# A change to a kernel

A Trainium2 kernel in Tile. Each change is traced through the code before it is run; then its result is given, and at the end why.

## The inputs

From the reference program:

~~~python
D_MODEL = 1024
BATCH = 1
SEQ = 256
DEPTH = 1
N_META = 16
HEAD_DIM = 64
ATTN_HEADS = (D_MODEL // 2) // HEAD_DIM
KV_HEADS = 2
GQA_GROUP = ATTN_HEADS // KV_HEADS
ATTN_WIDTH = ATTN_HEADS * HEAD_DIM
KV_WIDTH = KV_HEADS * HEAD_DIM
LRU_WIDTH = D_MODEL // 2
LRU_BLOCKS = 8
LRU_BLOCK = LRU_WIDTH // LRU_BLOCKS
LRU_C = 8.0
CONV_WIDTH = 4
WINDOW = 128
BLOCK = 128
PAD = BLOCK - N_META
MIX_WIDTH = ATTN_WIDTH + LRU_WIDTH
IN_WIDTH = ATTN_WIDTH + 2 * KV_WIDTH + 2 * LRU_WIDTH
D_FF = 4 * D_MODEL
EPS = 1e-6
NEG = -1e30
HEAD_DIM_2 = 128
N_HEADS_MOBA = 8
N_HEADS_GDN = 8
MOBA_WIDTH = N_HEADS_MOBA * HEAD_DIM_2
GDN_WIDTH = N_HEADS_GDN * HEAD_DIM_2
MOBA_BLOCK = 256
MOBA_TOPK = 3
MOBA_Q_CHUNK = 32
GDN_CHUNK = 64
ROPE_THETA = 10000.0
D_FF_2 = -(-8 * D_MODEL // (3 * 256)) * 256
PLE_DIM = 256
IN_SIZES = (MOBA_WIDTH, MOBA_WIDTH, MOBA_WIDTH, 3 * GDN_WIDTH, GDN_WIDTH,
            N_HEADS_GDN, N_HEADS_GDN, D_MODEL, D_MODEL)
IN_WIDTH_2 = int(sum(IN_SIZES))
def setup_inputs(seed=0):
    out = dict(first_inputs(seed))
    for name, value in second_inputs(seed + 1).items():
        if name != "x":
            out[name + "_2"] = value
    return out
def setup_inputs(seed=0):
    import zlib
    import numpy as np
    out = dict(_drawn_inputs(seed))
    spreads = {}
    factors = {'b_a': 30.738, 'b_x': 8.0, 'attn_sinks': 8.0}
    for name, (base, spread) in spreads.items():
        noise = np.random.default_rng([zlib.crc32(name.encode()), seed]).standard_normal(out[name].shape)
        drawn = base * np.exp(spread * noise) if base else spread * noise
        out[name] = __import__('jax').numpy.asarray(drawn.astype(out[name].dtype))
    for name, factor in factors.items():
        out[name] = (out[name] * factor).astype(out[name].dtype)
    return out
~~~

## The kernel

This version passes the check below. Parts that the changes do not touch are left out, as marked.

~~~python
from contextlib import ExitStack
import numpy as np
import concourse.bass as bass
from concourse import mybir
from concourse._compat import with_exitstack
F32 = mybir.dt.float32
F32R = mybir.dt.float32r
BF16 = mybir.dt.bfloat16
AF = mybir.ActivationFunctionType
ALU = mybir.AluOpType
AX = mybir.AxisListType
PSUM = bass.MemoryType.PSUM
P = 128
D = 1024
KD = D // P
T = 256
NM = 16
GW = 544
TM = T + NM
EPS = 1e-6
NEG = -1e30
NW, NR, NG = 9, 4, 36
TAILS = [5, 5, 5, 5]
HOP, AHEAD, SLACK, LEAD, URGENT = 0.2, 1.2, 0.0, 1.6, 2
ADD, SUB, MUL, MAX = ALU.add, ALU.subtract, ALU.mult, ALU.max
CST = {}
# ... lines 27 to 31 left out
NCST = _off
VEC = {}
_off = 0
for _n, _w in (("conv_w", 16), ("conv_b", 4), ("b_a", 4), ("b_x", 4), ("lam", 4), ("conv2", 96), ("gdn", 1)):
    VEC[_n] = (_off, _w)
    _off += _w
NVEC = _off
ROWS = {"g_pre_mix": 0, "g_post_mix": 1, "g_pre_ffn": 2, "g_post_ffn": 3, "ln_pre_mix": 4,
        "ln_post_mix": 5, "ln_pre_ffn": 6, "ln_post_ffn": 7, "ln_ple": 8}
WARM = 30
DHI, DCP = 0.0, 1.0
FIRST = "x0 x1 x2 x3 k0 k1 q0 q1 y0 y1"
MIXED = "01234567"
ORDER = "0 ga 1 2 3 pa z gb"
SAME = dict(act=0.1, dve=0.12, pool=0.1, pe=0.0, dma=0.0)
class Clock:
    def __init__(self):
        self.now = dict.fromkeys(("act", "dve", "pool", "pe", "dma"), 0.0)
        self.done, self.read, self.by = {}, {}, {}
        self.bank, self.user = {}, {}
    def of(self, *tiles):
        return max((self.done.get(t.tensor.name, 0.0) for t in tiles), default=0.0)
# ... lines 54 to 72 left out
def parts_of(x):
    n = x.tensor.name
    if not n.startswith("uT"):
        return [n]
    dims = [d[1] for d in x.ap[1:]]
    (k, c), m = divmod(x.offset, TM), dims[0] if len(dims) > 1 else 1
    return [f"{n}.{i}.{j}" for i in range(k // 4, (k + m - 1) // 4 + 1) for j in range(c // P, (c + dims[-1] - 1) // P + 1)]
class Timed:
    def __init__(self, clock, eng, name):
        self.clock, self.eng, self.name = clock, eng, name
# ... lines 83 to 117 left out
def griffin_then_moba_gdn_kernel(ctx: ExitStack, tc, a, out):
    nc = tc.nc
    clk = Clock()
    act, dve, pool, pe, dma = (Timed(clk, e, n) for e, n in (
        (nc.scalar, "act"), (nc.vector, "dve"), (nc.gpsimd, "pool"), (nc.tensor, "pe"), (nc.sync, "dma")))
    cp = ctx.enter_context(tc.tile_pool(name="cp", bufs=1))
    wp = ctx.enter_context(tc.tile_pool(name="wp", bufs=NW))
    hp = ctx.enter_context(tc.tile_pool(name="hp", bufs=1))
    pp = ctx.enter_context(tc.tile_pool(name="pp", bufs=8, space=PSUM))
    dp = ctx.enter_context(tc.tile_pool(name="dp", bufs=1, space=bass.MemoryType.DRAM))
    ctx.enter_context(tc.manual_schedule())
    def pt():
        t = pp.tile([P, 512], F32, tag="ps", name="ps")
        clk.bank[t.tensor.name] = 0.0
        return t
    def gt(n=512, dt=F32, nm="g"):
        return hp.tile([P, GW], dt, tag="g", name=nm, bufs=NG)[:, :n]
    def gr(nm="gr"):
        return [gt(dt=F32R, nm=nm) for _ in range(2)]
    def small(nm, shape, bufs=1):
        return hp.tile(list(shape), F32, tag=nm, name=nm, bufs=bufs)
    def a3(ap, n):
        return ap.rearrange("p (a b) -> p a b", a=n)
    def bc4(ap, n=4):
        return ap.unsqueeze(1).to_broadcast([P, n, ap.shape[1]])
    def bcr(ap, n, w=P):
        return ap.unsqueeze(2).to_broadcast([P, n, w])
    def blk(j):
        return slice(j * P, (j + 1) * P)
    def sub(tiles, k):
        if isinstance(tiles, list) and (k // 2 >= len(tiles) or tiles[k // 2] is None):
            return None
        return [x[:, (k % 2) * T:(k % 2 + 1) * T] for x in tiles[k // 2]]
    def mm(o, l, r, start=True, stop=True):
        pe.matmul(o, lhsT=l, rhs=r, start=start, stop=stop)
    def mm3(o, l, r, start, stop):
        mm(o, l[0], r[0], start, False)
        mm(o, l[0], r[1], False, False)
        mm(o, l[1], r[0], False, stop)
    def start_of(eng, src):
        return max(clk.now[eng], clk.of(src))
    def copy(dst, src):
        on_dve = start_of("dve", src) + (DCP if src.tensor.name in clk.bank else DHI)
        if on_dve < start_of("act", src):
            dve.tensor_copy(dst, src)
        else:
            act.activation(dst, src, AF.Copy)
    def hilo(src, hi, lo, eng=None):
        copy(hi, src)
        (eng or dve).tensor_tensor(lo, src, hi.bitcast(F32), op=SUB)
    def tr4(src):
        ps = pt()
        for j in range(4):
            pe.transpose(ps[:, blk(j)], src[:, blk(j)], ident)
        return ps
    ident = cp.tile([P, P], F32, name="ident")
    cst = cp.tile([P, NCST], F32, name="cst")
    vec = cp.tile([P, NVEC], F32, name="vec")
    bcv = cp.tile([P, 24], F32, name="bcv")
    mhalf = cp.tile([P, 8], F32, name="mhalf")
    ones = cp.tile([P, 1], F32, name="ones")
    def C(n, i=0, w=None):
        o, full = CST[n]
        return cst[:, o + i:o + i + (full if w is None else w)]
    def V(n, i, w=1):
        o, _ = VEC[n]
        return vec[:, o + i:o + i + w]
    jobs, posts, sides = [], [], []
    END = object()
    pos = dict(dma=0, prep=0, base=0, use=0, free=0)
    flat, raws, wts, half, extras, lows = [], {}, {}, [], {}, []
    def job(srcs, fn):
        jobs.append((srcs, fn))
    def weight_dma():
        i = pos["dma"]
        if i < len(flat):
            raws[i] = wp.tile([P, D], F32, tag="raw", name="raw", bufs=NR)
            clk.now["dma"] = max([clk.now["dma"]] + lows[i - NR:i - NR + 1] * (i >= NR))
            dma.dma_start(raws[i], flat[i])
            pos["dma"] += 1
            if i in extras:
                extras[i]()
    def split(i, j, src, hi, lo):
        hilo(src, hi, lo, pool if i < 2 and (i, j) != (0, 1) else dve)
    def prep():
        i = pos["prep"]
        if not half:
            assert i < pos["free"] + NW
            while pos["dma"] <= i:
                weight_dma()
            half[:] = [wp.tile([P, D], F32R, tag=n, name=n) for n in ("whi", "wlo")]
            split(i, 0, *[x[:, 0:512] for x in [raws[i]] + half])
            return
        split(i, 1, *[x[:, 512:D] for x in [raws.pop(i)] + half])
        lows.append(clk.of(half[1]))
        wts[i] = tuple(half)
        half.clear()
        pos["prep"] += 1
        while pos["dma"] < min(len(flat), pos["prep"] + NR):
            weight_dma()
    def arrival():
        return clk.of(raws[pos["prep"]]) if pos["prep"] in raws else 1e9
    def prefetch():
        while pos["prep"] < min(len(flat), pos["free"] + NW) and (
                pos["prep"] < pos["use"] + URGENT or
                max(clk.now["act"], clk.now["dve"], arrival()) < clk.now["pe"] + AHEAD):
            prep()
    def weight(j):
        i = pos["base"] + j
        pos["use"] = max(pos["use"], i + 1)
        while pos["prep"] <= i:
            prep()
        return wts[i]
    def free(j):
        pos["free"] = pos["base"] + j
        for i in [i for i in wts if i < pos["free"]]:
            del wts[i]
    def advance(s):
        y = next(s[1], END)
        if y is END:
            sides.remove(s)
        else:
            s[0] = () if y is None else y if isinstance(y, (tuple, list)) else (y,)
        return y is not END and y is not None
    def side(g, first=False):
        s = [(), g]
        sides.insert(0 if first else len(sides), s)
        advance(s)
    def tick(weights=True):
        for fn in posts[:]:
            posts.remove(fn)
            fn()
        for s in sides[:]:
            while s in sides and clk.of(*s[0]) + HOP <= clk.now["pe"] + (LEAD if isinstance(s[0], Soon) else SLACK):
                if not advance(s):
                    break
        if weights:
            prefetch()
    def idle():
        for fn in posts[:]:
            posts.remove(fn)
            fn()
        for s in [s for s in sides if not s[0]]:
            advance(s)
        todo = [s for s in sides if s[0]]
        if todo:
            s = min(todo, key=lambda s: clk.of(*s[0]))
            clk.now["pe"] = max(clk.now["pe"], clk.of(*s[0]) + HOP)
            advance(s)
        prefetch()
    def run():
        for srcs, _ in jobs:
            flat.extend(srcs)
        for srcs, fn in jobs:
            if pos["base"]:
                tick()
            fn()
            free(len(srcs))
            pos["base"] += len(srcs)
        while posts or sides:
            idle()
    def kview(w, n):
        return [[x[:, i * (D // n):(i + 1) * (D // n)] for i in range(n)] for x in w]
    def gain(n, scale=None, eng=dma):
        t = [gt(nm="gain") for _ in range(2)]
        for j in range(2):
            eng.dma_start(t[j], a["rows"][ROWS[n], j * 512:(j + 1) * 512].partition_broadcast(P))
            if scale is not None:
                pool.tensor_scalar(t[j], t[j], scale, None, op0=MUL)
        return t
    def pow_mhalf(dst, ss, scale, eps, eng):
        r, c = ss.shape
        ms = small("ms", (P, 8), 8)
        eng.tensor_scalar(ms[:r, :c], ss, scale, eps, op0=MUL, op1=ADD)
        pool.tensor_tensor(dst, ms[:r, :c], mhalf[:r, :c], op=ALU.pow)
    def sq_half(ss, j, src):
        r = src.shape[0]
        junk = hp.tile([P, 512], BF16, tag="junk", name="junk", bufs=2)
        act.activation(junk[:r], src, AF.Square, scale=1.0 / 32, accum_out=ss[:r, j:j + 1])
    def rstd(ss, r, eps):
        ms = small("ms", (P, 8), 8)
        dve.scalar_tensor_tensor(ms[:r, 0:1], in0=ss[:r, 0:1], scalar=eps, in1=ss[:r, 1:2], op0=ADD, op1=ADD)
        pool.tensor_tensor(ms[:r, 1:2], ms[:r, 0:1], mhalf[:r, 0:1], op=ALU.pow)
        return ms[:r, 1:2]
    def norm_of(hv, eps=EPS):
        ss = small("ss", (P, 2), 8)
        for j in range(2):
            sq_half(ss, j, hv[j])
        return rstd(ss, hv[0].shape[0], eps)
    def now(g):
        for _ in g:
            pass
    def u_T(us, dst, col):
        r = us[0].shape[0]
        for j in range(2):
            yield us[j]
            ps = a3(pt(), 4)
            for k in range(4):
                pe.transpose(ps[:, k, :r], us[j][:, blk(k)], ident[:r, :r])
            hilo(ps[:, :, :r], dst[0][:, 4 * j:4 * j + 4, col:col + r], dst[1][:, 4 * j:4 * j + 4, col:col + r])
    def uT_tiles():
        return [hp.tile([P, KD, TM], F32R, tag=f"uT{i}", name=f"uT{i}") for i in range(2)]
    def ws_pair(src, rhs, post):
        st = {}
        def fn(m):
            if m == 0:
                st["ps"] = pt()
            w = kview(weight(0), KD)
            for k in range(KD):
                mm3(st["ps"][:, m * T:(m + 1) * T], [x[k] for x in w], when(lambda: rhs(k)), k == 0, k == KD - 1)
                if k % 2:
                    tick()
            if m == 1:
                posts.append(lambda: post(st["ps"]))
        for m in range(2):
            job([src[m]], lambda m=m: fn(m))
    def ws_one(src, rhs, n, post):
        def fn():
            ps = pt()
            w = kview(weight(0), KD)
            for k in range(KD):
                mm3(ps[:, :n], [x[k] for x in w], rhs()(k), k == 0, k == KD - 1)
                if k % 2:
                    tick()
            posts.append(lambda: post(ps))
        job([src], fn)
    def tok_mm(ps, t, kk, w, u, cols=slice(0, 512)):
        w = kview(w, 2)
        for k in range(2):
            mm3(ps[t][:, 0:cols.stop - cols.start], [x[:, 2 * kk + k, blk(t)] for x in u], [x[k][:, cols] for x in w],
                kk == 0 and k == 0, kk == 3 and k == 1)
            tick()
    def tok_split(groups, after=None, cut=()):
# ... lines 351 to 353 left out
            def part(g, t, ks):
                u = U.get("next") or U["u"]
                for kk in ks:
                    c = 0
                    for x, n in zip(ps[g][t], widths[g]):
                        cols = slice(c, c + n)
                        tok_mm({t: x}, t, kk, weight(4 * g + kk), u, cols)
                        if kk == 3:
                            posts.append(lambda x=x, cols=cols: groups[g][1]({t: x}, t, *([cols] if cut else [])))
                        c += n
# ... lines 364 to 379 left out
    def when(u):
        while u() is None:
            idle()
        return u()
    def ko1(acc, w, u, j, t, first, last):
        mm3(acc[t][j], [x[:, blk(t)] for x in u], [x[j] for x in w], first, last)
    def ko(acc, src, u, first):
        def fn():
            if first:
                acc[:] = [[pt(), pt()] for t in range(2)]
            w = kview(weight(0), 2)
            for t in range(2):
                for j in range(2):
                    ko1(acc, w, when(u), j, t, first, False)
                    tick()
        job([src], fn)
    ready = {}
    tails = list(TAILS)
    def ko_tail(acc, srcs, us, chain):
# ... lines 399 to 412 left out
        job(list(srcs), fn)
    def chain_norm(g1, hv, eps, g2, dst, raw_T=False):
        def chain(acc, t, fin):
            ss = small("ss", (P, 2), 8)
# ... lines 417 to 424 left out
            yield Soon([ss])
            rs = rstd(ss, P, eps)
            yield Soon([rs])
            s2 = small("ss", (P, 2), 8)
            for j in range(2):
                dve.scalar_tensor_tensor(hv[t][j], in0=m[j], scalar=rs, in1=hv[t][j], op0=MUL, op1=ADD)
                if not raw_T:
                    sq_half(s2, j, hv[t][j])
            us = hv[t]
            if not raw_T:
                yield Soon([s2])
                rs = rstd(s2, P, EPS)
                us = []
                yield Soon([rs])
                for j in range(2):
                    us.append(gt(nm="u"))
                    dve.scalar_tensor_tensor(us[j], in0=hv[t][j], scalar=rs, in1=g2[j], op0=MUL, op1=MUL)
            yield from u_T(us, dst(), t * P)
            ready[t] = True
        return chain
    def softplus(dst, src, n):
        e = small("sp_e", (P, 16))[:, :n]
        act.activation(e, src, AF.Abs)
        act.activation(e, e, AF.Exp, scale=-1.0)
        s = small("sp_s", (P, 16))[:, :n]
        dve.tensor_scalar(s, e, 2.0, None, op0=ADD)
        dve.reciprocal(s, s)
        pool.tensor_tensor(s, s, e, op=MUL)
        s2 = small("sp_s2", (P, 16))[:, :n]
        pool.tensor_tensor(s2, s, s, op=MUL)
        p = small("sp_p", (P, 16))[:, :n]
        pool.tensor_scalar(p, s2, 2.0 / 19, None, op0=MUL)
        for c in (17, 15, 13, 11, 9, 7, 5, 3, 1):
            pool.tensor_scalar(p, p, 2.0 / c, None, op0=ADD)
            pool.tensor_tensor(p, p, s if c == 1 else s2, op=MUL)
        pool.tensor_scalar(s, src, 0.0, None, op0=MAX)
        pool.tensor_tensor(dst, s, p, op=ADD)
    def softmax4(parts, scale, sink, norm):
        mx = small("s_m", (P, 4), 4)
        sm = small("s_r", (P, 8), 4)
        for i, (s, src, mask, red) in enumerate(parts):
            dve.scalar_tensor_tensor(s, in0=src, scalar=scale, in1=mask, op0=MUL, op1=ADD)
            for x, (c0, c1) in red:
                dve.tensor_reduce(mx[:, c0:c1], x, axis=AX.X, op=MAX)
        if sink is not None:
            dve.tensor_tensor(a3(mx, 2), a3(mx, 2), sink, op=MAX)
        dve.tensor_scalar(mx, mx, -1.0, None, op0=MUL)
        yield mx
        for k, x in enumerate(norm):
            act.activation(x, x, AF.Exp, bias=mx[:, k:k + 1], accum_out=sm[:, k:k + 1])
        if sink is not None:
            dve.tensor_tensor(a3(mx, 2), a3(mx, 2), sink, op=ADD)
            act.activation(sm[:, 4:8], mx, AF.Exp)
        yield sm
        if sink is not None:
            dve.tensor_tensor(sm[:, 0:4], sm[:, 0:4], sm[:, 4:8], op=ADD)
        dve.reciprocal(sm[:, 0:4], sm[:, 0:4])
        for k, x in enumerate(norm):
            dve.tensor_scalar(x, x, sm[:, k:k + 1], None, op0=MUL)
        yield norm
    hh = [hp.tile([P, D], F32, name=f"h{t}") for t in range(2)]
    h = [[x[:, 0:512], x[:, 512:1024]] for x in hh]
    e_d = dp.tile([P, 2048], F32, name="e_d")
    praw = gt()
    wab = [gt() for i in range(2)]
    U = {}
    G = {}
    xmt = wp.tile([P, D], F32, tag="whi", name="xmt")
    xm = [xmt[:NM, j * 512:(j + 1) * 512] for j in range(2)]
    warm = gt(P, nm="warm")
    gc = small("gc", (P, KD))
    xT = [gt(GW, nm="xT") for _ in range(4)]
    dve.memset(warm, 1.0)
    dve.memset(mhalf, -0.5)
    dve.memset(ones, 1.0)
    hb, nl, spl, c4 = (small(n, (P, w)) for n, w in (("hb", 8), ("nl", 4), ("spl", 4), ("c4", 8)))
    def lru_consts():
        dve.tensor_scalar(hb, V("b_a", 0, 8), 0.5, None, op0=MUL)
        dve.tensor_scalar(nl, V("lam", 0, 4), -1.0, None, op0=MUL)
        softplus(spl, nl, 4)
        pool.tensor_scalar(c4[:, 0:4], spl, -4.0, None, op0=MUL)
        pool.tensor_scalar(c4[:, 4:8], spl, 4.0, None, op0=MUL)
    def vec_dma():
        dma.dma_start(vec, a["vec"])
    def attn_dma():
        dma.dma_start(bcv, a["bc"].partition_broadcast(P))
        dma.dma_start(cst[:, :400], a["cst"][:, :400])
    def cst_dma():
        dma.dma_start(cst[:, 400:], a["cst"][:, 400:])
    extras.update({4: lambda: dma.dma_start(wab[0], a["wab"][0]), 5: lambda: dma.dma_start(wab[1], a["wab"][1]),
                   7: attn_dma, 6: lambda: dma.dma_start(praw, a["pT"]), 20: cst_dma})
    pT = []
    S1 = dict(q=[], kv=[], mix=[None] * 8, att={}, lru=[], conv=[])
    def start():
        u = U["u"] = uT_tiles()
        def x_dma(i):
            dma.dma_start(xT[i], a["xT"][:, i * GW:(i + 1) * GW])
        def x_prep(k):
            x, g = xT[k // 2][:, (k % 2) * TM:(k % 2 + 1) * TM], gc[:, k:k + 1]
            act.activation(u[0][:, k, :], x, AF.Copy, scale=g)
            dve.scalar_tensor_tensor(u[1][:, k, :], in0=x, scalar=g, in1=u[0][:, k, :].bitcast(F32), op0=MUL, op1=SUB)
        act.dma_start(gc, a["gc"])
        x_dma(0)
        weight_dma()
        for i in (1, 2, 3):
            x_dma(i)
        weight_dma()
        dma.dma_start(xmt[:NM], a["meta"])
        dma.dma_start(ident, a["ident"])
        dma.dma_start(hh[0], a["x"][0:P, :])
        weight_dma()
        dma.dma_start(hh[1], a["x"][P:T, :])
        vec_dma()
        weight_dma()
        ps = pt()
        for _ in range(WARM):
            mm(ps[:, 0:P], warm, warm)
        x_prep(0)
        x_prep(1)
        prep()
        x_prep(2)
        x_prep(3)
        prep()
        for k in range(4, 8):
            x_prep(k)
        side(rms())
    def rms():
        dg = gt(TM, nm="dg")
        rows = ((xm, 0, NM), (h[0], NM, P), (h[1], NM + P, P))
        sq = []
        for hv, c, r in rows:
            yield hv
            sq.append(small("ss", (P, 2), 8))
            for j in range(2):
                sq_half(sq[-1], j, hv[j])
            yield sq[-1], ident
            rs = rstd(sq[-1], r, EPS)
            dve.tensor_scalar(dg[:r, c:c + r], ident[:r, :r], rs, None, op0=MUL)
        yield dg
        ps = pt()
        for c, r in ((NM, P), (NM + P, P), (0, NM)):
            mm(ps[:, c:c + r], warm[:r, :], dg[:r, c:c + r])
        rB = gt(TM, nm="rB")
        copy(rB, ps[:, :TM])
        S1["rB"] = rB
        yield vec
        lru_consts()
        yield praw
        pT[:] = gr()
        hilo(praw, *pT)
    job([], start)
    def scaled_by(ps, n, go):
        def g_():
            while "rB" not in S1:
                yield
            yield S1["rB"]
            x = gt(n)
            if n == TM:
                dve.tensor_tensor(x, ps[:, :TM], S1["rB"], op=MUL)
            else:
                dve.tensor_tensor(a3(x, 2), a3(ps, 2), S1["rB"][:, NM:].unsqueeze(1).to_broadcast([P, 2, T]), op=MUL)
            go(x)
        side(g_())
    def ple():
        accs = [[pt(), pt()] for t in range(2)]
# ... lines 590 to 595 left out
        def spill():
            for t in range(2):
                for j in range(2):
                    yield accs[t][j]
                    ev = gt(nm="ev")
                    copy(ev, accs[t][j])
                    k = 2 * t + j
                    dma.dma_start(e_d[:, k * 512:(k + 1) * 512], ev)
        side(spill())
    w1 = a["w1in"]
    def uc(c0, n):
        return lambda k: [x[:, k, c0:c0 + n] for x in U["u"]]
    def kv_post(c, ps):
        def go(t):
            S1["kv"].append(t)
            if c == 1:
                side(v_tok(t))
        scaled_by(ps, TM, go)
    def v_tok(vT):
        yield vT
        ps = pt()
        pe.transpose(ps[:NM, 0:P], vT[:, 0:NM], ident)
        for t in range(2):
            pe.transpose(ps[:, blk(1 + t)], vT[:, NM + t * P:NM + (t + 1) * P], ident)
        vtok = S1["vtok"] = a3(gt(3 * P), 3)
        dve.tensor_copy(vtok[:NM, 0, :], ps[:NM, 0:P])
        dve.tensor_copy(vtok[:, 1:3, :], a3(ps[:, P:3 * P], 2))
    def attn(j):
        qt, kT = S1["q"][j], S1["kv"][0]
        yield qt, kT
        pss = [pt(), pt()]
        for t in range(2):
            for b in range(2):
                r = slice(64 * b, 64 * b + 64)
                c, c0 = (slice(0, 144), 0) if t == 0 else (slice(144, 400), NM)
                mm(pss[b][:, c], qt[r, blk(t)], kT[r, c0:c0 + c.stop - c.start])
        sink = bcv[:, j:j + 5:4].unsqueeze(2).to_broadcast([P, 2, 2])
        s = [gt(400), gt(400)]
        pr = [s[b][:, c] for b in range(2) for c in (slice(0, 144), slice(144, 400))]
        yield from softmax4([(s[b], pss[b][:, 0:400], C("mask_a", 0, 400),
                              [(pr[2 * b + t], (2 * b + t, 2 * b + t + 1)) for t in range(2)]) for b in range(2)],
                            0.125, sink, pr)
        ps = [pt(), pt()]
        pT_ = [gt(), gt()]
        for b in range(2):
            p0, p1 = pr[2 * b:2 * b + 2]
            pe.transpose(ps[0][:, blk(b)], p0[:, NM:144], ident)
            pe.transpose(ps[0][:NM, blk(2 + b)], p0[:, 0:NM], ident)
            for kt in range(2):
                pe.transpose(ps[1][:, blk(2 * b + kt)], p1[:, blk(kt)], ident)
        copy(pT_[0][:, 0:T], ps[0][:, 0:T])
        copy(pT_[0][:NM, T:], ps[0][:NM, T:])
        copy(pT_[1], ps[1])
        while "vtok" not in S1:
            yield
        vtok = S1["vtok"]
        yield [vtok] + pT_
        po = pt()
        for b in range(2):
            r = slice(64 * b, 64 * b + 64)
            def pv(i, k, n=P):
                return pT_[i][:n, blk(k)]
            mm(po[r, 0:P], vtok[:NM, 0, r], pv(0, 2 + b, NM), True, False)
            mm(po[r, 0:P], vtok[:, 1, r], pv(0, b), False, True)
            mm(po[r, P:T], vtok[:, 1, r], pv(1, 2 * b), True, False)
            mm(po[r, P:T], vtok[:, 2, r], pv(1, 2 * b + 1), False, True)
        if j // 2 not in S1["att"]:
            S1["att"][j // 2] = gr("mixT")
        S1["mix"][j] = sub(S1["att"], j)
        hilo(po[:, :T], *S1["mix"][j])
    def q_post(c, ps):
        def go(x):
            S1["q"] += [x[:, 0:T], x[:, T:2 * T]]
            for m in range(2):
                side(attn(2 * c + m))
        scaled_by(ps, 2 * T, go)
    def xr_post(j, ps):
        c, m = divmod(j, 2)
        if m == 0:
            S1["lru"].append(dict(xc=gt(GW), at=gt(GW), m2=gt(GW), th=[gt(GW), gt(GW)]))
        L = S1["lru"][c]
        cols = slice(m * TM, (m + 1) * TM)
        x = L["xc"][:, cols]
        def go(xr):
            act.activation(x, xr, AF.Identity, scale=V("conv_w", 12 + j), bias=V("conv_b", j))
            for s in (1, 2, 3):
                dve.scalar_tensor_tensor(x[:, s:], in0=xr[:, :TM - s], scalar=V("conv_w", 4 * (3 - s) + j),
                                         in1=x[:, s:], op0=MUL, op1=ADD)
            side(lru_gates(L, j, cols))
        scaled_by(ps, TM, go)
    def lru_gates(L, j, cols):
        yield L["xc"]
        pg = []
        for i in range(2):
            pg.append(pt())
            mm(pg[i][:, :TM], wab[i][:, blk(j)], L["xc"][:, cols])
        for i in range(2):
            act.activation(L["th"][i][:, cols], pg[i][:, :TM], AF.Tanh, scale=0.5, bias=hb[:, 4 * i + j:4 * i + j + 1])
        act.activation(L["at"][:, cols], L["th"][0][:, cols], AF.Exp, scale=c4[:, j:j + 1], bias=c4[:, j:j + 1])
        act.activation(L["th"][0][:, cols], L["th"][0][:, cols], AF.Tanh, scale=c4[:, 4 + j:5 + j],
                       bias=c4[:, 4 + j:5 + j])
        if j % 2 == 0:
            return
        yield L["at"], L["th"][0], L["th"][1]
        pool.tensor_tensor(L["m2"], L["at"], L["at"], op=MUL)
        dve.scalar_tensor_tensor(L["xc"], in0=L["th"][1], scalar=1.0, in1=L["xc"], op0=ADD, op1=MUL)
        yield L["m2"]
        dve.scalar_tensor_tensor(L["m2"], in0=L["m2"], scalar=1.0, in1=L["th"][0], op0=ADD, op1=MUL)
        if j == 1:
            return
        yield [X["m2"] for X in S1["lru"]]
        for X in S1["lru"]:
            act.activation(X["m2"], X["m2"], AF.Sqrt, scale=0.0625)
        yield [X["m2"] for X in S1["lru"]]
        for X in S1["lru"]:
            pool.tensor_tensor(X["xc"], X["xc"], X["m2"], op=MUL)
            for m in range(2):
                c = slice(m * TM, (m + 1) * TM)
                dve.tensor_tensor_scan(X["m2"][:, c], X["at"][:, c], X["xc"][:, c], 0.0, op0=MUL, op1=ADD)
            X["done"] = True
    def yr_post(c, ps):
        def go(y):
            y2 = gt()
            act.activation(y2, y, AF.Square)
            side(rec(c, y, y2))
        scaled_by(ps, 2 * T, go)
    def rec(c, y, y2):
        yield y2
        dve.tensor_scalar(y2, y2, 0.044715, 1.0, op0=MUL, op1=ADD)
        pool.tensor_tensor(y2, y2, y, op=MUL)
        yield y2
        act.activation(y2, y2, AF.Tanh, scale=float(np.sqrt(2.0 / np.pi)))
        yield y2
        dve.scalar_tensor_tensor(y, in0=y2, scalar=1.0, in1=y, op0=ADD, op1=MUL)
        while "done" not in S1["lru"][c]:
            yield
        yield S1["lru"][c]["m2"]
        pool.tensor_tensor(a3(y, 2), a3(y, 2), a3(S1["lru"][c]["m2"], 2)[:, :, NM:], op=MUL)
        yield y
        t = gr("mixT")
        hilo(y, *t)
        for m in range(2):
            S1["mix"][4 + 2 * c + m] = [x[:, m * T:(m + 1) * T] for x in t]
    for part in FIRST.split():
        c = int(part[1])
        if part[0] == "x":
            ws_one(w1[c], lambda: uc(0, TM), TM, lambda ps, c=c: xr_post(c, ps))
        elif part[0] == "k":
            ws_one(w1[4 + c], lambda: uc(0, TM), TM, lambda ps, c=c: kv_post(c, ps))
        elif part[0] == "q":
            ws_pair(w1[6 + 2 * c:8 + 2 * c], uc(NM, T), lambda ps, c=c: q_post(c, ps))
        else:
            ws_pair(w1[10 + 2 * c:12 + 2 * c], uc(NM, T), lambda ps, c=c: yr_post(c, ps))
    job([a["wple"][0], a["wple"][1]], ple)
    def new_u():
        if "next" not in U:
            U["next"] = uT_tiles()
        return U["next"]
    def boundary_chain(eps):
        g1, g2 = [None, None], [None, None]
        return g1, g2, chain_norm(g1, h, eps, g2, new_u)
    def kouter(src, us, chain, load):
        acc = []
        n = len(us)
        tail = tails.pop(0)
        for c in range(n - tail):
            ko(acc, src[c], us[c], c == 0)
            if c == 0:
                posts_at(load)
        ko_tail(acc, [src[c] for c in range(n - tail, n)], us[n - tail:], chain)
    def posts_at(fn):
        srcs, body = jobs[-1]
        def wrapped():
            posts.append(fn)
            body()
        jobs[-1] = (srcs, wrapped)
    def load_gains(pairs_):
        def load():
            for dst, n in pairs_:
                dst[:] = gain(n)
        return load
# ... lines 777 to 779 left out
    def hm4(t, r, hms):
        ps = tr4(r)
        for c in range(2):
            hilo(a3(ps[:, c * T:(c + 1) * T], 2), *[a3(x, 2)[:, :, blk(t)] for x in hms[c]])
# ... lines 784 to 787 left out
        def u_of(k):
            return lambda: sub(hms, k)
# ... lines 790 to 804 left out
    def hm_of(r, c, hms):
        t = gr("hm")
        hilo(r, *t)
        hms[c] = t
    def first1(hms):
        def post(ps, t):
            if t == 0:
                hms[0], hms[1] = gr("hm"), gr("hm")
            x = gt()
            act.activation(x, ps[t], AF.Relu)
            dve.tensor_tensor(x, x, x, op=MUL)
            def g_():
                yield x
                hm4(t, x, hms)
            side(g_())
        tok_split([(a["ff1t"][0], post)])
    def up1(c, hms):
        def post(ps):
            r = gt()
            act.activation(r, ps, AF.Relu)
            dve.tensor_tensor(r, r, r, op=MUL)
            hm_of(r, c, hms)
        ws_pair(a["ff1"][2 * c:2 * c + 2], uc(0, T), post)
# ... lines 828 to 830 left out
    glr = [hp.tile([P, 2, 8], F32R, name=f"glr{i}") for i in range(2)]
    mgt = hp.tile([P, P], F32R, name="mgt")
    neg, ea, hgn = small("neg", (P, 8)), small("ea", (P, 8)), small("hgn", (P, 1))
    def f2(ap):
        return ap.rearrange("p a b -> p (a b)")
# ... lines 836 to 871 left out
    def rope(ps, dst):
        dve.tensor_tensor(a3(dst[:, :512], 2), a3(ps, 2), C("cos").unsqueeze(1).to_broadcast([P, 2, T]), op=MUL)
        tmp = gt()
        for i in (64, 0):
            dve.tensor_tensor(a3(tmp[64 - i:P - i], 2), a3(ps[i:i + 64], 2),
                              C("sin")[i:i + 64].unsqueeze(1).to_broadcast([64, 2, T]), op=MUL)
        pool.tensor_tensor(dst, dst, tmp, op=ADD)
# ... lines 879 to 909 left out
    def v_post(i):
        def post(ps, t):
            x = gt()
            copy(x, ps[t])
            S2["v"][i].append(x)
        return post
    def qk_post(p, n):
        def post(ps):
            x = gt()
            rope(ps, x)
            S2["qk"][p].append(x)
            if n == "k":
                side(moba2(S2["qk"][p], S2["v"][p // 2], p % 2, S2["ya"]))
        return post
# ... lines 924 to 927 left out
    def tanh_post(lst):
        def post(ps):
            t = gt()
            act.activation(t, ps, AF.Tanh, scale=0.5)
            lst.append(t)
        return post
    def pa_post(c):
        def post(ps):
            dve.scalar_tensor_tensor(S2["ma"][c], in0=S2["ma"][c], scalar=1.0, in1=ps, op0=ADD, op1=MUL)
        return post
    def z_post(ps):
        th = gt()
        act.activation(th, ps, AF.Tanh, scale=0.5)
        dve.scalar_tensor_tensor(th, in0=th, scalar=1.0, in1=ps, op0=ADD, op1=MUL)
        S2["gz"].append(th)
    def pb_post(c):
        def post(ps):
            tg = S2["tgb"][c]
            dve.scalar_tensor_tensor(tg, in0=tg, scalar=1.0, in1=ps, op0=ADD, op1=MUL)
            pool.tensor_tensor(tg, tg, S2["ma"][c], op=ADD)
            def g_():
                yield tg
                t = gr("mgT")
                hilo(tg, *t)
                S2["mg"].append(t)
            side(g_())
        return post
    def qkv_post(p, q):
        def post(ps):
            f = S2["f"][p] or dict(heads=(2 * p, 2 * p + 1))
            S2["f"][p] = f
            xc = gt()
            col = [4 * (q * 8 + h) + 3 for h in f["heads"]]
            for m in range(2):
                act.activation(xc[:, m * T:(m + 1) * T], ps[:, m * T:(m + 1) * T], AF.Copy, scale=V("conv2", col[m]))
            for s in (1, 2, 3):
                for m in range(2):
                    o = m * T
                    dve.scalar_tensor_tensor(xc[:, o + s:o + T], in0=ps[:, o:o + T - s],
                                             scalar=V("conv2", col[m] - s), in1=xc[:, o + s:o + T],
                                             op0=MUL, op1=ADD)
            th = gt()
            def g_():
                yield xc
                act.activation(th, xc, AF.Tanh, scale=0.5)
                yield th
                dve.scalar_tensor_tensor(xc, in0=th, scalar=1.0, in1=xc, op0=ADD, op1=MUL)
                f["qkv"[q] + "2"] = xc
                if q == 0:
                    gm = gr("gm")
                    h0 = f["heads"][0]
                    for i in range(2):
                        c = glr[i][:, :, h0:h0 + 2].rearrange("p t h -> p h t").unsqueeze(3)
                        pool.tensor_tensor(gm[i].rearrange("p (h t n) -> p h t n", h=2, t=2),
                                           c.to_broadcast([P, 2, 2, P]),
                                           C("mle").unsqueeze(1).unsqueeze(1).to_broadcast([P, 2, 2, P]), op=MUL)
                    yield gm
                    pd = pt()
                    for i in range(2):
                        mm(pd, mgt, gm[i], i == 0, i == 1)
                    f["dec"] = gt()
                    act.activation(f["dec"], pd, AF.Exp)
                if q == 2:
                    side(gdn(f, p))
            side(g_())
        return post
    def halves(x, half):
        return x.rearrange("p (j b e c) -> p j b e c", j=4, e=2, c=half)
    def chunked(x, half, j):
        if half == 32:
            return x[:, 0:T].rearrange("p (h b j c) -> p h j b c", h=2, b=2, j=2)[:, j // 2, j % 2]
        return packed(x, half)[:, j]
    def packed(x, half):
        return x[:, 0:T].rearrange("p (j b c) -> p j b c", j=4, c=half)
    def flat_rows(sc):
        return sc.rearrange("(j b) (r c) -> (b r) j c", j=4, r=16)
    def sums4(ps, dst):
        junk = hp.tile([P, 512], BF16, tag="junk", name="junk", bufs=2)
        for j in range(4):
            act.activation(junk[:, blk(j)], ps[:, blk(j)], AF.Square, accum_out=dst[:, j:j + 1])
    def gdn(f, p):
        heads, q2, k2, v2 = f["heads"], f["q2"], f["k2"], f["v2"]
        dec = f.pop("dec")
        h2 = slice(heads[0], heads[0] + 2)
        yield k2
        sk, sq, rk, bk, nk, aq = (small(n, (P, 4), 4) for n in ("sk", "sq", "rk", "bk", "nk", "aq"))
        kt = tr4(k2)
        sums4(kt, sk)
        ks = gt()
        dve.tensor_tensor(a3(ks[:, 0:T], 2), a3(kt, 4)[:, 0::2, :], bcr(es[:, 0, h2], 2), op=MUL)
        yield sk, dec
        dve.tensor_scalar(sk, sk, 4e-6, None, op0=ADD)
# ... lines 1020 to 1024 left out
        dve.tensor_tensor(atT, pg, dec, op=MUL)
        pool.tensor_tensor(a3(atT, 4), a3(atT, 4), bc4(C("mle")), op=MUL)
        yield rk
        dve.tensor_tensor(bk, rk, rk, op=MUL)
# ... lines 1029 to 1031 left out
        A = gt()
# ... lines 1033 to 1038 left out
        sc = [dp.tile([32, T], F32, name=f"sc{p}{i}") for i in range(2)]
        X = gt()
# ... lines 1041 to 1050 left out
        dve.tensor_tensor(a3(vb, 4), a3(ps, 4), bcr(nk, 4), op=MUL)
# ... lines 1052 to 1066 left out
        M = gt()
# ... lines 1068 to 1073 left out
        Z, X = gt(), gt()
        dve.tensor_tensor(Z.rearrange("p (j b c) -> p j b c", j=4, b=8), cmp.unsqueeze(2).to_broadcast([P, 4, 8, 16]),
                          C("bd").rearrange("p (b c) -> p b c", b=8).unsqueeze(1).to_broadcast([P, 4, 8, 16]), op=MUL)
        for lv in range(3):
# ... lines 1078 to 1090 left out
            Q = gt()
# ... lines 1092 to 1129 left out
        S = ks[:, T:2 * T]
# ... lines 1131 to 1137 left out
        R = gt()
# ... lines 1139 to 1174 left out
    def pairs_of(src, rhs, post, cs=range(4)):
        for c in cs:
            ws_pair(src[2 * c:2 * c + 2], rhs, post(c))
    def qkv_jobs(p):
        for q in range(3):
            ws_pair(a["w2qkv"][6 * p + 2 * q:6 * p + 2 * q + 2], uc(0, T), qkv_post(p, q))
# ... lines 1181 to 1199 left out
        def post_g(ps, t):
            x = gt()
            act.activation(x, ps[t], AF.Tanh, scale=0.5)
            dve.scalar_tensor_tensor(x, in0=x, scalar=1.0, in1=ps[t], op0=ADD, op1=MUL)
            st[t] = x
        def post_u(ps, t):
            if t == 0:
                hms[0], hms[1] = gr("hm"), gr("hm")
            dve.tensor_tensor(st[t], st[t], ps[t], op=MUL)
            def g_():
                yield st[t]
                hm4(t, st[t], hms)
            side(g_())
        tok_split([(a["ffgt"][0], post_g), (a["ffut"][0], post_u)])
    def up2(c, hms):
        st = {}
        def post_g(ps):
            r = st["r"] = gt()
            act.activation(r, ps, AF.Tanh, scale=0.5)
            dve.scalar_tensor_tensor(r, in0=r, scalar=1.0, in1=ps, op0=ADD, op1=MUL)
        def post_u(ps):
            r = st["r"]
            dve.tensor_tensor(r, r, ps, op=MUL)
            hm_of(r, c, hms)
        ws_pair(a["ffg"][2 * c:2 * c + 2], uc(0, T), post_g)
        ws_pair(a["ffu"][2 * c:2 * c + 2], uc(0, T), post_u)
    g1 = [None, None]
    E = []
# ... lines 1228 to 1230 left out
        def g_():
            for t in range(2):
                ev = [gt(nm="e") for j in range(2)]
                for j in range(2):
                    k = 2 * t + j
                    dma.dma_start(ev[j], e_d[:, k * 512:(k + 1) * 512])
                yield ev
                rs = norm_of(ev)
                yield rs
                for j in range(2):
                    dve.scalar_tensor_tensor(ev[j], in0=ev[j], scalar=rs, in1=g[j], op0=MUL, op1=MUL)
                E.append(ev)
        side(g_())
    ffn(11, first2, up2, a["ffdown"], chain_norm(g1, h, 4 * EPS, None, new_u, True), load_e)
    def fin(j):
        def post(ps, t, c):
            r = gt()[:, c]
            act.activation(r, ps[t][:, 0:c.stop - c.start], AF.Tanh, scale=0.5)
            dve.scalar_tensor_tensor(r, in0=r, scalar=1.0, in1=E[t][j][:, c], op0=ADD, op1=MUL)
            (dve if t else pool).tensor_tensor(r, r, h[t][j][:, c], op=ADD)
            dma.dma_start(out[blk(t), j * 512 + c.start:j * 512 + c.stop], r)
        return post
    tok_split([(a["wpg"][j], fin(j)) for j in range(2)], cut=([512], [256, 256]))
    run()
def _ws(w):
    k, n = w.shape
    return np.ascontiguousarray(
        w.reshape(k // P, P, n // P, P).transpose(2, 1, 0, 3)).reshape(n // P, P, k)
def _ko(w):
    return np.ascontiguousarray(w.reshape(w.shape[0] // P, P, w.shape[1]))
def _tok(w):
    k, n = w.shape
    return np.ascontiguousarray(
        w.reshape(4, 2, P, n // 512, 512).transpose(3, 0, 2, 1, 4)).reshape(n // 512, 4, P, 1024)
# ... lines 1265 to 1283 left out
    return np.ascontiguousarray(np.concatenate([c[n] for n in CST], axis=1).astype(np.float32))
# ... lines 1285 to 1321 left out
    def cols(v, n):
        return v.reshape(-1, n, P).transpose(2, 0, 1).reshape(P, -1)
# ... lines 1324 to 1333 left out
def kernel(**inputs):
# ... lines 1335 to 1339 left out
    for name, arr in layout(inputs).items():
        arrays["in_" + name] = arr
        aps[name] = nc.dram_tensor("in_" + name, arr.shape, F32, kind="ExternalInput").ap()
    out = nc.dram_tensor("out_0", (T, D), F32, kind="ExternalOutput").ap()
# ... lines 1344 to 1348 left out
~~~

## The check

Each version is built for the chip and then run in the instruction-level simulator with its race detector on. The run must end, and the outputs must be finite and agree with the reference within bounds. A version can fail by a data race, a semaphore race, a deadlock, NaN or inf, wrong values, a read of memory that it has not written, or a refusal by the build. The simulator fills memory that was never written with NaN and refuses most reads of bytes that still belong to an earlier tile. Tile gives a tile its slot at its first write; tiles of one tag take their slots in the order in which the code first writes them, while other ready work may be reordered; a deadlock over slots is found when the kernel is built. The race detector takes semaphore waits and drains, with what follows from them, as order. Queue order serves between TensorE's matmuls and transposes, except in the row-tile case below; on another engine it does not order a compute instruction's write after an earlier compute instruction's read, whatever the distance. It also counts as data races, when nothing orders them, two engines on one PSUM bank and 32-partition quadrant, reads included; two matmuls from different row tiles of one tiling mode into one bank and quadrant; and two Pool instructions in which different Q7 cores both read or both write the same 16 partitions, the cores being counted from each operand's start partition. A wait on an engine's compute instruction covers its earlier compute instructions. Most reads of SBUF or PSUM bytes last written under another tensor's name are refused, padding included.

## Change 1, to the kernel above

~~~diff
--- before.py
+++ after.py
@@ -38,7 +38,7 @@
 NVEC = _off
 ROWS = {"g_pre_mix": 0, "g_post_mix": 1, "g_pre_ffn": 2, "g_post_ffn": 3, "ln_pre_mix": 4,
         "ln_post_mix": 5, "ln_pre_ffn": 6, "ln_post_ffn": 7, "ln_ple": 8}
-WARM = 30
+WARM = 18
 DHI, DCP = 0.0, 1.0
 FIRST = "x0 x1 x2 x3 k0 k1 q0 q1 y0 y1"
 MIXED = "01234567"
@@ -185,6 +185,7 @@
     jobs, posts, sides = [], [], []
     END = object()
     pos = dict(dma=0, prep=0, base=0, use=0, free=0)
+    also = []
     flat, raws, wts, half, extras, lows = [], {}, {}, [], {}, []
     def job(srcs, fn):
         jobs.append((srcs, fn))
@@ -193,12 +194,17 @@
         if i < len(flat):
             raws[i] = wp.tile([P, D], F32, tag="raw", name="raw", bufs=NR)
             clk.now["dma"] = max([clk.now["dma"]] + lows[i - NR:i - NR + 1] * (i >= NR))
-            dma.dma_start(raws[i], flat[i])
+            if i:
+                dma.dma_start(raws[i], flat[i])
+            else:
+                dma.dma_start(raws[i][:, 0:512], flat[i][:, 0:512])
+                also[0]()
+                dma.dma_start(raws[i][:, 512:D], flat[i][:, 512:D])
             pos["dma"] += 1
             if i in extras:
                 extras[i]()
     def split(i, j, src, hi, lo):
-        hilo(src, hi, lo, pool if i < 2 and (i, j) != (0, 1) else dve)
+        hilo(src, hi, lo)
     def prep():
         i = pos["prep"]
         if not half:
@@ -465,22 +471,21 @@
         for i, (s, src, mask, red) in enumerate(parts):
             dve.scalar_tensor_tensor(s, in0=src, scalar=scale, in1=mask, op0=MUL, op1=ADD)
             for x, (c0, c1) in red:
-                dve.tensor_reduce(mx[:, c0:c1], x, axis=AX.X, op=MAX)
+                dve.tensor_reduce(mx[:, c0:c1], x, axis=AX.X, op=MAX, negate=True)
         if sink is not None:
-            dve.tensor_tensor(a3(mx, 2), a3(mx, 2), sink, op=MAX)
-        dve.tensor_scalar(mx, mx, -1.0, None, op0=MUL)
+            dve.tensor_tensor(a3(mx, 2), a3(mx, 2), sink[1], op=ALU.min)
         yield mx
         for k, x in enumerate(norm):
             act.activation(x, x, AF.Exp, bias=mx[:, k:k + 1], accum_out=sm[:, k:k + 1])
         if sink is not None:
-            dve.tensor_tensor(a3(mx, 2), a3(mx, 2), sink, op=ADD)
+            dve.tensor_tensor(a3(mx, 2), a3(mx, 2), sink[0], op=ADD)
             act.activation(sm[:, 4:8], mx, AF.Exp)
         yield sm
         if sink is not None:
             dve.tensor_tensor(sm[:, 0:4], sm[:, 0:4], sm[:, 4:8], op=ADD)
         dve.reciprocal(sm[:, 0:4], sm[:, 0:4])
         for k, x in enumerate(norm):
-            dve.tensor_scalar(x, x, sm[:, k:k + 1], None, op0=MUL)
+            act.activation(x, x, AF.Copy, scale=sm[:, k:k + 1])
         yield norm
     hh = [hp.tile([P, D], F32, name=f"h{t}") for t in range(2)]
     h = [[x[:, 0:512], x[:, 512:1024]] for x in hh]
@@ -519,6 +524,7 @@
         u = U["u"] = uT_tiles()
         def x_dma(i):
             dma.dma_start(xT[i], a["xT"][:, i * GW:(i + 1) * GW])
+        also[:] = [lambda: x_dma(1)]
         def x_prep(k):
             x, g = xT[k // 2][:, (k % 2) * TM:(k % 2 + 1) * TM], gc[:, k:k + 1]
             act.activation(u[0][:, k, :], x, AF.Copy, scale=g)
@@ -526,7 +532,7 @@
         act.dma_start(gc, a["gc"])
         x_dma(0)
         weight_dma()
-        for i in (1, 2, 3):
+        for i in (2, 3):
             x_dma(i)
         weight_dma()
         dma.dma_start(xmt[:NM], a["meta"])
@@ -540,26 +546,27 @@
         for _ in range(WARM):
             mm(ps[:, 0:P], warm, warm)
         x_prep(0)
+        prep()
         x_prep(1)
-        prep()
-        x_prep(2)
-        x_prep(3)
-        prep()
-        for k in range(4, 8):
-            x_prep(k)
-        side(rms())
-    def rms():
         dg = gt(TM, nm="dg")
-        rows = ((xm, 0, NM), (h[0], NM, P), (h[1], NM + P, P))
-        sq = []
-        for hv, c, r in rows:
-            yield hv
-            sq.append(small("ss", (P, 2), 8))
-            for j in range(2):
-                sq_half(sq[-1], j, hv[j])
-            yield sq[-1], ident
-            rs = rstd(sq[-1], r, EPS)
-            dve.tensor_scalar(dg[:r, c:c + r], ident[:r, :r], rs, None, op0=MUL)
+        def rest():
+            for k in range(2, KD):
+                yield
+                x_prep(k)
+        def stats():
+            for hv, c, r in ((h[0], NM, P), (h[1], NM + P, P), (xm, 0, NM)):
+                ss = small("ss", (P, 2), 8)
+                for j in range(2):
+                    yield hv[j]
+                    sq_half(ss, j, hv[j])
+                yield ss
+                rs = rstd(ss, r, EPS)
+                yield rs
+                dve.tensor_scalar(dg[:r, c:c + r], ident[:r, :r], rs, None, op0=MUL)
+            side(rms(dg))
+        side(rest())
+        side(stats())
+    def rms(dg):
         yield dg
         ps = pt()
         for c, r in ((NM, P), (NM + P, P), (0, NM)):
@@ -620,16 +627,19 @@
         vtok = S1["vtok"] = a3(gt(3 * P), 3)
         dve.tensor_copy(vtok[:NM, 0, :], ps[:NM, 0:P])
         dve.tensor_copy(vtok[:, 1:3, :], a3(ps[:, P:3 * P], 2))
+    nsink = small("nsink", (P, 8))
     def attn(j):
         qt, kT = S1["q"][j], S1["kv"][0]
         yield qt, kT
+        if j == 0:
+            dve.tensor_scalar(nsink, bcv[:, 0:8], -1.0, None, op0=MUL)
         pss = [pt(), pt()]
         for t in range(2):
             for b in range(2):
                 r = slice(64 * b, 64 * b + 64)
                 c, c0 = (slice(0, 144), 0) if t == 0 else (slice(144, 400), NM)
                 mm(pss[b][:, c], qt[r, blk(t)], kT[r, c0:c0 + c.stop - c.start])
-        sink = bcv[:, j:j + 5:4].unsqueeze(2).to_broadcast([P, 2, 2])
+        sink = [x[:, j:j + 5:4].unsqueeze(2).to_broadcast([P, 2, 2]) for x in (bcv, nsink)]
         s = [gt(400), gt(400)]
         pr = [s[b][:, c] for b in range(2) for c in (slice(0, 144), slice(144, 400))]
         yield from softmax4([(s[b], pss[b][:, 0:400], C("mask_a", 0, 400),
@@ -705,7 +715,7 @@
             return
         yield [X["m2"] for X in S1["lru"]]
         for X in S1["lru"]:
-            act.activation(X["m2"], X["m2"], AF.Sqrt, scale=0.0625)
+            act.activation(X["m2"], X["m2"], AF.Sqrt, scale=0.25)
         yield [X["m2"] for X in S1["lru"]]
         for X in S1["lru"]:
             pool.tensor_tensor(X["xc"], X["xc"], X["m2"], op=MUL)
@@ -715,18 +725,10 @@
             X["done"] = True
     def yr_post(c, ps):
         def go(y):
-            y2 = gt()
-            act.activation(y2, y, AF.Square)
-            side(rec(c, y, y2))
+            act.activation(y, y, AF.Gelu_apprx_tanh)
+            side(rec(c, y))
         scaled_by(ps, 2 * T, go)
-    def rec(c, y, y2):
-        yield y2
-        dve.tensor_scalar(y2, y2, 0.044715, 1.0, op0=MUL, op1=ADD)
-        pool.tensor_tensor(y2, y2, y, op=MUL)
-        yield y2
-        act.activation(y2, y2, AF.Tanh, scale=float(np.sqrt(2.0 / np.pi)))
-        yield y2
-        dve.scalar_tensor_tensor(y, in0=y2, scalar=1.0, in1=y, op0=ADD, op1=MUL)
+    def rec(c, y):
         while "done" not in S1["lru"][c]:
             yield
         yield S1["lru"][c]["m2"]
@@ -968,11 +970,6 @@
                                              op0=MUL, op1=ADD)
             th = gt()
             def g_():
-                yield xc
-                act.activation(th, xc, AF.Tanh, scale=0.5)
-                yield th
-                dve.scalar_tensor_tensor(xc, in0=th, scalar=1.0, in1=xc, op0=ADD, op1=MUL)
-                f["qkv"[q] + "2"] = xc
                 if q == 0:
                     gm = gr("gm")
                     h0 = f["heads"][0]
@@ -981,6 +978,12 @@
                         pool.tensor_tensor(gm[i].rearrange("p (h t n) -> p h t n", h=2, t=2),
                                            c.to_broadcast([P, 2, 2, P]),
                                            C("mle").unsqueeze(1).unsqueeze(1).to_broadcast([P, 2, 2, P]), op=MUL)
+                yield xc
+                act.activation(th, xc, AF.Tanh, scale=0.5)
+                yield th
+                dve.scalar_tensor_tensor(xc, in0=th, scalar=1.0, in1=xc, op0=ADD, op1=MUL)
+                f["qkv"[q] + "2"] = xc
+                if q == 0:
                     yield gm
                     pd = pt()
                     for i in range(2):
~~~

### Trace

1. The diff in order:
- `WARM` 30 to 18: fewer warm-up matmuls into one PSUM tile.
- `also`, and `weight_dma` for weight 0 in two halves with `also[0]()` between them: `raws[0]` columns 0:512 and 512:1024, plus `xT[1]`.
- `split` drops its engine choice; `lo` now always comes from VectorE.
- `softmax4`: negated reduce, `min` with `sink[1]`, the multiply by -1 removed, final scaling moved to ScalarE.
- `start`: `x_dma(1)` moved, one `prep()` instead of two, `x_prep(2..7)` moved into generator `rest()`, statistics into generator `stats()`; tiles `uT0`, `uT1`, `dg`, `ss`.
- `nsink` [P, 8], written in `attn(0)`, read in every `attn(j)`.
- `Sqrt` scale 0.0625 to 0.25, and `rec` without its gelu steps, which become `AF.Gelu_apprx_tanh` in `yr_post`.
- `qkv_post`: the `gm` products move ahead of `yield xc`.

2. `WARM`. The tile `ps` is only a target for `mm(ps[:, 0:P], warm, warm)`, and nothing reads it. The count affects only timing and the modelled PE clock.

3. Weight 0 in halves. Is `also` filled before `also[0]()`? `also[:] = [lambda: x_dma(1)]` is in `start` ahead of the first `weight_dma()`, and the first job is `job([], start)`. The halves 0:512 and 512:1024 cover all 1024 columns. The emitted loads are x0, half a, x1, half b, x2, x3, so each `xT` tile is loaded once. Closed.

4. `split`. `hilo(src, hi, lo)` passes `eng=None`, which selects `dve`; the operands are [P, 512] in SBUF. The one `prep()` in `start` makes the first half of weight 0. The first job's `weight(0)` finds `pos["prep"]` = 0 and loops until the second half exists. Both halves precede the first real matmul.

5. `softmax4` arithmetic. Let M be the row maximum. With `negate=True` taken as a negated result, mx = -M. Then min(-M, -sink) = -max(M, sink), which is the old value. Adding `sink[0]` gives sink - max, as before. `AF.Copy` with a `[P, 1]` scale is the form `x_prep` already uses. The caller `moba2` is left out, so its arguments are not judged.

6. `nsink`. Could `attn(1)` read it before `attn(0)` writes it? Both sides are made in one `go`, `attn(0)` first, and both wait on the same tensors `x` and `kT`. `tick` walks `sides` in list order and `idle` takes the first minimum, so `attn(0)` passes its yield first and emits the write of columns 0:8. The strided reads j and j+4 stay within 0..7. `attn_dma` hangs on weight 7, which is the second weight of q0, so `bcv` is loaded earlier. Closed.

7. Gelu scaling. Formerly y carried 2·gelu, xc carried a factor 2, and the root carried 0.25: product 1. Now y carries gelu, xc 2, the root sqrt(0.25) = 0.5: product 1. The values agree.

8. `rest()`. Does every `u[:, k, :]` get written before the first job's matmul reads it? `start` emits `x_prep(0)` and `x_prep(1)`. The generator is:
   `for k in range(2, KD): yield; x_prep(k)`.
   `side(rest())` calls `advance` once, which stops at the bare `yield` for k = 2 with nothing written. `s[0]` becomes `()`.

9. How much does a `tick` advance it? The line is `if not advance(s): break`, and `advance` returns `y is not END and y is not None`. A bare yield gives None, so the result is False and the loop breaks. One `tick` therefore emits at most one `x_prep`.

10. How many ticks come first? In `run`, `if pos["base"]: tick()` guards the tick before each job. The `start` job has no sources, so `pos["base"]` is still 0 when the x0 job begins: no tick there. `weight(0)` calls `prep` only; `prep`, `hilo` and `weight_dma` never advance a side.

11. The x0 job by hand, from `ws_one`: `mm3(ps[:, :n], [x[k] for x in w], rhs()(k), ...)` then `if k % 2: tick()`.
- k = 0: reads `u[:, 0]`, written. No tick.
- k = 1: reads `u[:, 1]`, written. Tick 1: `x_prep(2)` at most.
- k = 2: reads `u[:, 2]`, written if tick 1 advanced. No tick.
- k = 3: reads `u[:, 3]`. `x_prep(3)` is still behind the yield. Not written. Tick 2: `x_prep(3)`.
- k = 4: reads `u[:, 4]`, not written.
- k = 5: not written; tick 3 emits `x_prep(4)`.
- k = 7: reads `u[:, 7]`, when at most `x_prep(4)` has been emitted.

12. Does some guard hold those reads? `ws_one` calls `rhs()` directly, without `when`. `uc` returns a function that slices `U["u"]`, which is set at the top of `start`. Even `when` would see only that it is not None. The other `side`, `stats()`, does not touch `u`. `Timed.__getattr__` is left out, but `sides` is local to the kernel function and not handed to `Clock` or `Timed`, so a timed matmul cannot advance `rest()`.

13. Could dependency tracking repair it? The read is traced before the write, so the later `x_prep(3)` becomes a write after a read and lands behind the matmul. `uT0` and `uT1` are first allocated here under their own tags, and the columns for k = 3 have no earlier writer under that name. The matmul reads unwritten bytes, on every schedule.

14. `stats()`. `dg` is allocated in `start`; three row groups write it before `side(rms(dg))`, so `rms` reads written columns. `ident` is loaded in `start`. The order of the groups changed, with no effect on the sums.

15. `qkv_post`. `gm` reads `glr`, written in `gdn_gates`, which is left out, so whether `glr` always precedes the moved read stays open. It would be met much later in any case.

16. Weighing. The arithmetic hunks and `nsink` hold. The certain fault is in the first real job: matmuls for k = 3 to 7 read `uT` columns that `rest()` has not yet filled. It should show as a read of never-written memory. The NaN fill could instead surface as NaN, the close alternative, but the cause is the unwritten read.

Verdict before the run: it reads memory that it has not written, or goes out of bounds (chance of passing: 4 in 100).

### Result

The version read memory that it had not written, or went out of bounds.

~~~text
RuntimeError: Attempt to read data for sbuf tensor uT0_110 (id: 41) accessed memory that's uninitialized
~~~

## Trying a fix

Steps 8 to 13 found it: `uT0_110` is the `u[0]` tile, read by the x0 matmul at k = 3 before `rest()` emits `x_prep(3)`. `uc` must complete any preparation its index needs; `rest()` may still run ahead.

~~~diff
--- before.py
+++ after.py
@@ -187,4 +187,5 @@
     pos = dict(dma=0, prep=0, base=0, use=0, free=0)
     also = []
+    owed = []
     flat, raws, wts, half, extras, lows = [], {}, {}, [], {}, []
     def job(srcs, fn):
@@ -551,7 +552,8 @@
         dg = gt(TM, nm="dg")
         def rest():
-            for k in range(2, KD):
+            while owed:
                 yield
-                x_prep(k)
+                if owed:
+                    owed.pop(0)()
         def stats():
             for hv, c, r in ((h[0], NM, P), (h[1], NM + P, P), (xm, 0, NM)):
@@ -565,4 +567,5 @@
                 dve.tensor_scalar(dg[:r, c:c + r], ident[:r, :r], rs, None, op0=MUL)
             side(rms(dg))
+        owed[:] = [lambda k=k: x_prep(k) for k in range(2, KD)]
         side(rest())
         side(stats())
@@ -612,5 +615,9 @@
     w1 = a["w1in"]
     def uc(c0, n):
-        return lambda k: [x[:, k, c0:c0 + n] for x in U["u"]]
+        def at(k):
+            while owed and KD - len(owed) <= k:
+                owed.pop(0)()
+            return [x[:, k, c0:c0 + n] for x in U["u"]]
+        return at
     def kv_post(c, ps):
         def go(t):
~~~

`rhs()(k)` is evaluated before `mm3` emits its matmuls, so columns through k are written first, whatever the ticks do. The list is empty after k = 7, and no tile is added. The remaining risks were hidden by the first fault: the moved `gm` products may read `glr` before the left-out gates write it, and `negate=True` or the gelu function may behave differently than assumed. Those weigh moderately. Chance of passing: 73 in 100.

The patched version passed the check.

The run bears out the forecast: with `owed` emptied up to k before each `uc` read, the patched version passed; it was not run on a chip. The patch cures the fault and keeps `rest()` as a generator. It gives up the freedom to leave a preparation later than its read: in the x0 job some `x_prep` calls are now emitted between matmuls on demand. The hunks on `gm`, `negate=True` and the gelu function passed only together, none tested alone.

## Why change 1 failed

Two things decide. Tile orders a read after a write only if the write is emitted first, and by the printed `advance` and `tick` a bare `yield` ends a side's turn in that `tick`. Before the change, `start` emitted all eight `x_prep` calls itself, and that protected the reads.

A chip would be harmed too (not run): by the code, those matmuls consume SBUF columns before their writer is issued.

The trace in hindsight. Deciding steps 8 to 11 hold, with at most one `x_prep` per tick, no tick before the x0 job, and k = 3 read ahead of its writer.

Step 12 touched the left-out `Timed.__getattr__` but closed on `sides` being local to the kernel function.

The first result settles step 16's alternative: the simulator refused the read, so NaN did not surface first. The patched version keeps the hunks of steps 5 and 15 and passed the check. For the simulator, that supports the assumed meaning of `negate=True` and leaves no failure from the unseen `moba2` arguments or from the moved read of `glr`.

To carry over. When straight-line writes move into a generator that a tick loop advances, count how many steps one tick grants, here one per bare `yield`, and compare that trip by trip with the first unguarded reads.
